# A change to a kernel

A Trainium2 kernel in raw Bass. Each change is traced through the code before it is run; then its result is given, and at the end why.

## The inputs

From the reference program:

~~~python
D_MODEL = 1024
BATCH = 1
SEQ = 2048
DEPTH = 2
DEC_BATCH = 8
DEC_SEQ = 16
PAST_LEN = 128
CHUNK = 64
N_PAST_CHUNKS = 8
PAST_BAND = N_PAST_CHUNKS * CHUNK
BAND = (N_PAST_CHUNKS + 1) * CHUNK
MIX_WIDTH = 3 * D_MODEL // 4
X_WIDTH = D_MODEL // 4
D_INNER = MIX_WIDTH + X_WIDTH
HD_A = 64
H_A = MIX_WIDTH // HD_A
REL_CLIP = 128
DK_B = 128
DV_B = 128
H_B = MIX_WIDTH // DK_B
H_X = 4
HD_X = X_WIDTH // H_X
N_MEM = 256
N_MIXERS = 2
N_A = (DEPTH + 1) // 2
N_B = DEPTH // 2
D_PROJ = 3 * MIX_WIDTH + X_WIDTH + D_INNER
EPS = 1e-6
NEG = -1e30
F32 = jnp.float32
kernel_name = 'hybrid_streaming_encoder_step'
_drawn_inputs = setup_inputs
def setup_inputs(seed: int = 0) -> dict:
    key = jax.random.key(seed)
    ks = jax.random.split(key, 18)
    band_len = min(PAST_BAND, PAST_LEN)
    def nrm(k, shape, s=1.0):
        return s * jax.random.normal(k, shape, F32)
    return {
        'x_prompt': nrm(ks[0], (BATCH, SEQ, D_MODEL)),
        'x_sample': nrm(ks[1], (DEC_BATCH, DEC_SEQ, D_MODEL)),
        'cache_a_k': nrm(ks[2], (N_A, DEC_BATCH, band_len, H_A, HD_A)),
        'cache_a_v': nrm(ks[3], (N_A, DEC_BATCH, band_len, H_A, HD_A)),
        'state_b': nrm(ks[4], (N_B, DEC_BATCH, H_B, DK_B, DV_B), 0.3),
        'cache_mem_k': nrm(ks[5], (DEPTH, DEC_BATCH, N_MEM, H_X, HD_X)),
        'cache_mem_v': nrm(ks[6], (DEPTH, DEC_BATCH, N_MEM, H_X, HD_X)),
        'mem_prompt': nrm(ks[7], (BATCH, N_MEM, D_MODEL)),
        'ln_g': 1.0 + nrm(ks[8], (DEPTH, D_MODEL), 0.02),
        'w_in': nrm(ks[9], (DEPTH, D_MODEL, D_PROJ), D_MODEL ** -0.5),
        'w_out': nrm(ks[10], (DEPTH, D_INNER, D_MODEL), D_INNER ** -0.5),
        'rel_bias_table': nrm(ks[11], (N_A, H_A, 2 * REL_CLIP + 1), 0.5),
        'lower_bounds': nrm(ks[12], (N_B, MIX_WIDTH)),
        'hgrn_norm_g': 1.0 + nrm(ks[13], (N_B, MIX_WIDTH), 0.02),
        'mem_norm_g': 1.0 + nrm(ks[14], (DEPTH, D_MODEL), 0.02),
        'w_mem_kv': nrm(ks[15], (DEPTH, D_MODEL, 2 * X_WIDTH), D_MODEL ** -0.5),
        'final_g': 1.0 + nrm(ks[16], (D_MODEL,), 0.02),
    }
def setup_inputs(seed=0):
    import zlib
    import numpy as np
    out = dict(_drawn_inputs(seed))
    spreads = {}
    factors = {'hgrn_norm_g': 6.024, 'mem_norm_g': 2.773, 'final_g': 2.858}
    for name, (base, spread) in spreads.items():
        noise = np.random.default_rng([zlib.crc32(name.encode()), seed]).standard_normal(out[name].shape)
        drawn = base * np.exp(spread * noise) if base else spread * noise
        out[name] = __import__('jax').numpy.asarray(drawn.astype(out[name].dtype))
    for name, factor in factors.items():
        out[name] = (out[name] * factor).astype(out[name].dtype)
    return out
~~~

## The kernel

This version passes the check below. Parts that the changes do not touch are left out, as marked.

~~~python
from contextlib import ExitStack
import concourse.bass as bass
from concourse import mybir
F32 = mybir.dt.float32
F32R = mybir.dt.float32r
U32 = mybir.dt.uint32
ALU = mybir.AluOpType
ACT = mybir.ActivationFunctionType
AX_X = mybir.AxisListType.X
P = 128
D = 1024
KD = D // P
SEQ = 2048
NT = SEQ // P
TS = NT
# ... lines 16 to 20 left out
HX = 4
NMEM = 256
# ... lines 23 to 28 left out
DEPTH = 2
BIG = 1e30
GQ, GK, GV, GX, GG = 0, MG, 2 * MG, 3 * MG, 3 * MG + 2
HALF, SHALF = 2 * P, P // 2
# ... lines 33 to 42 left out
def kept(step):
    p, c, _ = place(step)
# ... lines 45 to 52 left out
def wait(eng, sem, value):
    if not (isinstance(value, int) and value <= 0):
        eng.wait_ge(sem, value)
def counted(eng, value):
    return value if isinstance(value, int) else eng.to_reg(value)
def sweep(eng, first, last, per, body):
    n = (last - first) // per
    for r in range(min(per, last - first)):
        body(first + r, r)
    if n > 1:
        with eng.Fori(1, n) as i:
            for r in range(per):
# ... lines 65 to 70 stand in the diff
    def __enter__(self):
        return self
    def __call__(self, name):
        self.held.append(self.ctx.enter_context(self.nc.semaphore(name)))
        return self.held[-1]
    def software(self, name):
        return self._software.enter_context(self.nc.semaphore(name))
    def __exit__(self, *error):
        if error[0] is None:
            with self.nc.Block() as block:
                @block.gpsimd
                def _(pool):
# ... lines 83 to 85 left out
    def ranges(self):
        numbers = sorted(s.num for s in self.held)
        first = [n for n in numbers if n - 1 not in numbers]
        last = [n for n in numbers if n + 1 not in numbers]
        return [range(a, b + 1) for a, b in zip(first, last)]
class Ahead:
    def __init__(self, sem, name):
        self.sem, self.loads = sem(name), []
# ... lines 94 to 96 left out
    def wait(self, eng):
        eng.wait_ge(self.sem, 16 * len(self.loads))
class Keep:
# ... lines 100 to 106 left out
    def widen(self, eng, ext, ext_row, h):
        eng.wait_ge(self.s_row, 16)
        eng.dma_start(ext[h:h + 1], ext_row[h:h + 1].unsqueeze(1).to_broadcast([1, P, 768])).then_inc(self.s_ext, 16)
class Early:
    COUNT, TILES = 5, [TS, 0, 1, 2, 3]
    def __init__(self, nc, sem, sb_far, small, w_in, neg_half):
        x4 = sb_far("np_x4", [P, 4, D])
        self.x = [sb_far("np_xs", [P, D])[:]] + [x4[:, i] for i in range(4)]
        self.first = Ahead(sem, "pj1_first0")
        self.first.buf = sb_far("pj1_wraw0", [P, KD, 2 * P])
        self.first.loads = [(self.first.buf[:], w_in[1].rearrange("(k p) (c n) -> c p k n", p=P, n=2 * P)[ORDER[0]])]
        self.junk = sb_far("np_junk", [P, D], mybir.dt.bfloat16)
        self.ss, self.ms, self.rs = small
        self.neg_half = neg_half
        self.s_in = [sem(f"np_in{i}") for i in range(self.COUNT)]
        self.s_sq, self.s_ms, self.s_rs, self.s_xn = (sem(f"np_{n}") for n in ("sq", "ms", "rs", "xn"))
        self.s_ko, self.s_last = sem("pb_ko"), sem("pb_last")
    def square(self, nc, act, t):
        act.wait_ge(self.s_in[t], 16)
        wait(act, self.s_sq, t)
        nc.scalar.activation(self.junk[:], self.x[t], ACT.Square, accum_out=self.ss[:, t:t + 1]).then_inc(self.s_sq, 1)
# ... lines 128 to 130 left out
    def root(self, nc, pool, t):
        pool.wait_ge(self.s_ms, t + 1)
        nc.gpsimd.tensor_tensor(self.rs[:, t:t + 1], self.ms[:, t:t + 1], self.neg_half[:, 0:1], ALU.pow).then_inc(self.s_rs, 1)
    def scale(self, nc, dve, t):
        dve.wait_ge(self.s_rs, t + 1)
        nc.vector.tensor_scalar(self.x[t], self.x[t], self.rs[:, t:t + 1], None, ALU.mult).then_inc(self.s_xn, 1)
# ... lines 137 to 141 left out
class Opening:
    RING = 5
    SWIDE = 2 * P + P
    def __init__(self, sem, sb, far):
# ... lines 146 to 149 left out
        sb("pb_hold1", [P, (KD - 1) * D + MG * self.RING * P])
        self.vring = sb("pb_v", [P, self.RING, MIX])
# ... lines 152 to 156 left out
        self.HELD = self.RING * MIX + 2 * KD * P + MG * P + 2 * P + MG * P + KD * P
        self.vspare = self.vring[:, 1:self.RING].rearrange("p s c -> p (s c)").rearrange("p (i b n) -> p i b n", i=3, n=P)
        self.s_ldq, self.s_ldv, self.s_ldg = (sem(f"pb_{n}0") for n in ("ldq", "ldv", "ldg"))
        self.s_raw, self.s_val = ([sem(f"pb_{n}{i}") for i in range(3)] for n in ("raw", "val"))
# ... lines 161 to 165 left out
    def fill(self, sp, v, b):
# ... lines 167 to 169 left out
        half = slice(b % 2 * P, (b % 2 + 1) * P)
        new = slice(2 * P + b * SL, 2 * P + (b + 1) * SL)
        for part, at in ((half, 511), (new, 639)):
# ... lines 173 to 181 left out
        for at, to, src, done in ((0, self.raw[0], part(mk, 0, 0), self.s_raw[0]), (1, self.raw[1], part(mk, 0, 1), self.s_raw[0]),
                                  (2, self.vspare[:, 0], part(mv, 0, 0), self.s_val[0]),
                                  (3, self.vspare[:, 1], part(mv, 0, 1), self.s_val[0]),
                                  (4, self.late[0], part(mk, 1, 0), self.s_raw[1]), (5, self.late[1], part(mk, 1, 1), self.s_raw[1]),
                                  (6, self.vspare[:, 2], part(mv, 1, 0), self.s_val[1]),
                                  (7, self.q[:], cols(GQ, MG), self.s_ldq), (8, self.xq[:], cols(GX, 2), self.s_ldq),
# ... lines 188 to 193 left out
class Sample:
    STEPS = 4
    def __init__(self, sem, sb, far):
        self.ins = sb("sm_in", [P, 4, MIX])
# ... lines 198 to 219 left out
    def step(self, nc, dve, i):
# ... lines 221 to 232 left out
        nc.vector.tensor_tensor(self.tm[2 * m].unsqueeze(2), tot[:, :, 0], tot[:, :, 1], ALU.mult).then_inc(self.s_st, 1)
# ... lines 234 to 242 left out
class Halves:
# ... lines 244 to 247 left out
    def __init__(self, nc, sem, l):
        self.nc, self.l = nc, l
        self.sum, self.hi, self.lo = {}, {}, {}
        self.s_raw, self.s_hi, self.s_lo, self.s_add = (sem(f"x{l}_{n}") for n in ("raw", "hi", "lo", "add"))
# ... lines 252 to 284 left out
    def high(self, nc, act, p, j):
        if j in self.SUMS:
            act.wait_ge(self.s_add, 5 * p + self.MADE[min(p, 1)][j])
        nc.scalar.copy(self.of(self.hi, p, j), self.source(p, j)).then_inc(self.s_hi, 1)
# ... lines 289 to 292 left out
class Terms:
# ... lines 294 to 297 left out
    def __init__(self, sem, l, w_in, tsum):
# ... lines 299 to 301 left out
        self.raw, self.first = [], []
        self.hi, self.lo, self.sum = {}, {}, {}
        self.s_w = [sem.software(f"pj{l}_w{i}") for i in range(2)]
        self.s_dve, self.s_pool, self.s_hi, self.s_lo, self.s_mm, self.s_free = (
            sem(f"pj{l}_{n}") for n in ("wdve", "wpool", "wh", "wl", "mm", "free"))
# ... lines 307 to 324 left out
    def loaded(self, eng, c):
        if c < 2:
            self.first[c].wait(eng)
# ... lines 328 to 340 left out
    def add(self, nc, eng, step):
        _, c, j = place(step)
# ... lines 343 to 348 left out
        on.tensor_tensor(self.sum[j][:], self.raw_of(c, a), self.raw_of(c, b), op).then_inc(done, 1)
    def keep(self, sp, step):
        _, c, j = place(step)
# ... lines 352 to 358 left out
    def fetch(self, sp, step):
        p, _, j = place(step)
# ... lines 361 to 364 left out
        sp.dma_start(self.sum[j][:], self.tsum[c, j]).then_inc(self.s_tld[j], 16)
    def high(self, nc, act, step):
        p, c, j = place(step)
        wait(act, self.s_mm, step - TERMS + 1)
        if p > 0:
            act.wait_ge(self.s_tld[j], 16 * ((p - 1) * (WPAIRS - 1) + c))
        elif j in self.PLAIN:
            self.loaded(act, c)
        else:
            self.summed(act, c, j)
        nc.scalar.mul(self.hi[j][:], self.source(step), scale_of(column(step // TERMS), self.l)).then_inc(self.s_hi, 1)
# ... lines 376 to 382 left out
class Room:
    WIDE = 2 * (HALF + SHALF)
# ... lines 385 to 391 left out
        self.ss, self.ms, self.rs = (sb(f"pj{l}_{n}", [P, 4 * (PASSES - 1)]) for n in ("ss", "ms", "rs"))
class Chain:
    def __init__(self, eng, sem):
        self.eng, self.sem, self.n = eng, sem, 0
# ... lines 396 to 399 left out
def hybrid_encoder(nc, x_prompt, x_sample, cache_a_k, cache_a_v, state_b, cache_mem_k, cache_mem_v, mem_prompt,
# ... lines 401 to 404 left out
    with top, nc.allow_non_contiguous_dma(reason="channel vectors onto partitions, and the small bias table"):
# ... lines 406 to 421 left out
        ident = sb("ident", [P, P])
        g_ln = sb("g_ln", [P, 2, KD])
        g_mem = sb("g_mem", [P, 2, KD])
# ... lines 425 to 435 left out
        def x_of(t):
            return xs_t if isinstance(t, int) and t == TS else xp_t[t]
# ... lines 438 to 460 left out
        with Semaphores(nc, software) as sem3, ExitStack() as memory:
            with ExitStack() as outer:
                with Semaphores(nc, software) as sem1:
# ... lines 464 to 470 left out
                    with ExitStack() as ctx:
# ... lines 472 to 483 left out
                        w.raws(early.first.buf, early.first)
# ... lines 485 to 507 left out
def begin(nc, sem, sb_in, ps_in, v, x, w, x_of, keep):
    ident, g_ln, g_mem, g_hgrn, lb, lb1 = (v[n] for n in ("ident", "g_ln", "g_mem", "g_hgrn", "lb", "lb1"))
    neg_half, seqmask, mem_kT, mem_v, ext_row = (v[n] for n in ("neg_half", "seqmask", "mem_kT", "mem_v", "ext_row"))
    extv, kv, s_row, s_out = keep.extv, keep.kv, keep.s_row, keep.s_out
    RING, PIECES, PER = 5, 8, 2
    order = ["m0", "m1", TS, 0, 1, 2, 3]
    S_ALL = len(order)
    s_in = [sem(f"bg_in{i}") for i in range(S_ALL)]
    HELD = [0, 1, 2, 3, 0, 1, 0, 1]
    s_wkv = [sem(f"bg_wkv{i}") for i in range(4)]
# ... lines 518 to 523 stand in the diff
        return isinstance(order[s], str)
    def mem_before(s):
        return sum(is_mem(i) for i in range(s))
    def mem_rows(s):
# ... lines 528 to 537 stand in the diff
        gall = sb("bg_gall", [44, P])
        tab = sb("bg_tab", [HA, 2 * CLIP + 1])
        xt = [sb(f"bg_x{i}", [P, D]) for i in range(RING)]
        sq = sb("bg_sq", [P, D], mybir.dt.bfloat16)
        wkv = [sb(f"bg_wkvb{i}", [P, 2, 2 * XW]) for i in range(2)] + keep.wkv
        ss, ms, rs = (sb(f"bg_{n}", [P, S_ALL]) for n in ("ss", "ms", "rs"))
        xT = [sb(f"bg_xT{l}", [P, KD, NMEM]) for l in range(DEPTH)]
        lbraw, lbd, lbe, lbr = (sb(f"bg_{n}", [P, MG]) for n in ("lbraw", "lbd", "lbex", "lbr"))
        TP = [[ps(f"bg_tp{i}{h}", [P, 512]) for h in range(2)] for i in range(2)]
        KV = [ps(f"bg_kv{i}", [P, 512]) for i in range(4)]
        with nc.Block() as block:
            @block.sync
            def _(sp):
                def load(s):
                    if s >= RING:
                        sp.wait_ge(s_tp, 2 * (s - RING) + 2)
                    if is_mem(s):
                        t = mem_rows(s)
                        src = v["mem_prompt"][0, t * P:(t + 1) * P]
                    else:
                        src = x_of(order[s])
                    sp.dma_start(xt[s % RING][:], src).then_inc(s_in[s], 16)
                def piece(j):
                    l, c = divmod(j, PIECES // DEPTH)
                    if j >= 4:
                        sp.wait_ge(s_piece, j - 3 if j < 6 else j - 1)
# ... lines 564 to 584 left out
                w.first[0].issue(sp)
# ... lines 586 to 589 left out
                sp.wait_ge(s_piece, 4)
                w.first[1].issue(sp)
# ... lines 592 to 598 left out
            def _(act):
                at = 0
                for src, n in ((v["ln_g"], DEPTH * KD), (v["mem_norm_g"], DEPTH * KD), (v["hgrn_norm_g"], MG),
                               (v["lower_bounds"], MG)):
                    act.dma_start(gall[at:at + n], src.rearrange("l (k p) -> (l k) p", p=P)).then_inc(s_gall, 16)
                    at += n
                act.dma_start(tab[:], v["rel_bias_table"][0]).then_inc(s_tab, 16)
                def square(s):
                    act.wait_ge(s_in[s], 16)
# ... lines 608 to 616 stand in the diff
                        nc.scalar.copy(mem_kT[:, l, :, t * P:(t + 1) * P],
# ... lines 618 to 640 stand in the diff
            @block.gpsimd
            def _(pool):
                link = Chain(pool, c_pool)
                link(nc.gpsimd.memset(ident[:], 0.0))
                link(nc.gpsimd.affine_select(out=ident[:], in_=ident[:], compare_op=ALU.not_equal, fill=1.0,
                                             base=0, pattern=[[-1, P]], channel_multiplier=1))
                link(nc.gpsimd.memset(neg_half[:], -0.5))
                link(nc.gpsimd.memset(seqmask[:], 1.0))
                link(nc.gpsimd.affine_select(out=seqmask[:], in_=seqmask[:], compare_op=ALU.is_ge, fill=0.0,
# ... lines 650 to 652 left out
                for s in range(S_ALL):
                    pool.wait_ge(s_ms, s + 1)
                    nc.gpsimd.tensor_tensor(rs[:, s:s + 1], ms[:, s:s + 1], neg_half[:, 0:1], ALU.pow).then_inc(s_rs, 1)
            @block.vector
            def _(dve):
# ... lines 658 to 661 left out
                def scale(s):
                    dve.wait_ge(s_rs, s + 1)
                    nc.vector.tensor_scalar(xt[s % RING][:], xt[s % RING][:], rs[:, s:s + 1], None, ALU.mult).then_inc(s_xn, 1)
# ... lines 665 to 672 left out
                scale(0)
                dve.wait_ge(s_turn, 1)
                at = 0
                for dst, n in ((g_ln[:].rearrange("p l k -> p (l k)"), DEPTH * KD),
                               (g_mem[:].rearrange("p l k -> p (l k)"), DEPTH * KD), (g_hgrn[:], MG), (lbraw[:], MG)):
                    ins = nc.vector.tensor_copy(dst, KV[0][:, at:at + n])
                    at += n
                ins.then_inc(s_gt, 1)
                dve.wait_ge(s_gt, 1)
                nc.vector.tensor_tensor(lbd[:], lbraw[:], lbraw[:], ALU.subtract).then_inc(s_lbx, 1)
# ... lines 683 to 701 stand in the diff
                            if order[s] == TS:
                                for i, at in enumerate((0, HALF)):
                                    nc.vector.tensor_tensor(x.raw0[h, i][:, :, at:at + SHALF], turned[:, :, i * SHALF:(i + 1) * SHALF],
                                                            gain.to_broadcast([P, 4, SHALF]), ALU.mult).then_inc(x.s_raw, 1)
                            else:
                                i, at = order[s] // 2, order[s] % 2 * P + (SHALF if order[s] < 2 else 0)
                                nc.vector.tensor_tensor(x.raw0[h, i][:, :, at:at + P], turned, gain.to_broadcast([P, 4, P]), ALU.mult
# ... lines 709 to 721 stand in the diff
                    w.add(nc, dve, j)
                for j in range(TERMS):
                    x.low(nc, dve, 0, j)
                for j in range(4):
                    w.low(nc, dve, j)
                dve.wait_ge(s_kvev, 2)
                nc.vector.tensor_copy(mem_v[:, 0], kv[:, 0:2, XW:2 * XW])
                dve.wait_ge(s_kvev, 4)
                nc.vector.tensor_copy(mem_v[:, 1], kv[:, 2:4, XW:2 * XW])
# ... lines 731 to 742 stand in the diff
                        if k % 4 == 3:
                            ins.then_inc(s_tp, 1)
                def product(n):
                    j, r = divmod(n, 4)
                    l, c = divmod(j, PIECES // DEPTH)
                    t, kk = divmod(r, 2)
                    k = c * PER + kk
# ... lines 750 to 760 stand in the diff
                        pe.wait_ge(s_kvev, i + 1)
                        for g in range(2):
# ... lines 763 to 768 stand in the diff
                    tile(s)
                    for n in share(s):
                        if n == 0:
# ... lines 772 to 778 stand in the diff
    s_cp, s_cb, s_sig, s_post = (sem(f"pj{l}_{n}") for n in ("cp", "cb", "sig", "post"))
    s_mm = w.s_mm
    s_st = samp.s_store if l else opening.s_st
    s_st2 = samp.s_store2 if l else None
    s_rawa = sem(f"pj{l}_rawa")
    s_in = [sem.software(f"pj{l}_in{i}") for i in range(2)]
    s_sq, s_ms, s_rs, s_xn, s_tp = (sem(f"pj{l}_{n}") for n in ("sq", "ms", "rs", "xn", "tp"))
    TURNS = [(0, 0), (1, 0), (2, 0), (0, 1), (3, 1), (4, 1), (3, 0), (4, 0), (1, 1), (2, 1)]
    ON_ACT = [(2, 0), (4, 1), (4, 0), (2, 1)]
    LOWS = {5: 1, 6: 3, 8: 0, 10: 2, 12: 4, 13: 5, 14: 6}
    if l:
        x.evacuated = 8
    RAWS, TURNED = x.evacuated, len(TURNS) * l
    lb, lb1 = v["lb"], v["lb1"]
    def place_of(i):
        at = (i - 1) % 2 * P + (SHALF if i < 3 else 0)
# ... lines 795 to 802 left out
    def before(q):
        return sum(2 * each(i) for i in range(q))
    def each(q):
        return COUNT[kind_of(q)]
    def rank(q):
        return sum(each(i) > 0 for i in range(q))
    def older(q):
        return max([i for i in range(q) if each(i)], default=0)
    def gates_stored(q, b):
        return 16 * sum(1 + 2 * (i < WPAIRS) for i in range(q) if kind_of(i) == forget and rank(i) % 2 == b)
    NOUT, LATER = (3, 13) if l else (2, 11)
    def stored(q):
        return 16 * sum(1 + 2 * (i < WPAIRS) for i in range(q % NOUT, q + 1, NOUT))
    with ExitStack() as ctx:
# ... lines 817 to 825 left out
        WIDE, nat, out, sig, junk, ss, ms, rs = (
            room.WIDE, room.nat, room.out, room.sig, room.junk, room.ss, room.ms, room.rs)
# ... lines 828 to 831 left out
        TP = ps(f"pj{l}_tp", [P, 512])
        SPACE = [B76[:, 0], B76[:, 1], B1[:], B52[:, 1], B4[:], B52[:, 0], TP[:], B3[:]]
        BANK = [B1[:], B52[:, 1], B4[:], B52[:, 0], B3[:], B76[:, 1], B76[:, 0]]
        def halves(q, row, h, step):
            p = q // WPAIRS
            n = x.width(p)
            at = SHALF if p else 0
            return bass.AP(out[q % NOUT][:].tensor, row * WIDE + (HALF + SHALF if h else at),
                           [[2 * WIDE, P], [WIDE * (step != "across") + (HALF + SHALF - at) * (step != "down"), 2], [1, n]])
        def half(q, row, h):
            return halves(q, row, h, "down")[:, 0]
        def twice(a, n):
            return a.unsqueeze(1).to_broadcast([P, 2, n])
        def row_of(q, row):
            p = q // WPAIRS
            return slice(0, WIDE) if p == 0 else slice(SHALF, SHALF + 2 * HALF)
# ... lines 848 to 853 left out
        with nc.Block() as block:
            @block.sync
            def _(sp):
# ... lines 857 to 866 left out
                def place_in(to, buf, p, s_done):
                    sp.dma_start(to[:, :, 2 * HALF * p:2 * HALF * (p + 1)].rearrange("g p n -> p g n"),
                                 buf[:, :, SHALF:SHALF + 2 * HALF]).then_inc(s_done, 16)
# ... lines 870 to 873 left out
                def load_sample(c, j):
                    tok = slice(SEQ, NTOK)
                    if (c, j) == (1, 2):
# ... lines 877 to 881 left out
                        sp.wait_ge(s_tp, TURNED + 2 * TILES)
# ... lines 883 to 932 left out
            def _(pool):
# ... lines 934 to 943 left out
                def load_tile(i):
                    if i == 0 and l:
                        pool.wait_ge(s_tp, TURNED)
                    wait(pool, s_tp, TURNED + 2 * (i - 1) if i > 1 else 0)
# ... lines 948 to 952 left out
                for t in range(ALL):
# ... lines 954 to 957 left out
                    if l == 0 and (p, c, j) == (PASSES - 1, 4, 0):
                        pool.wait_ge(s_rs, TILES)
                        pool.wait_ge(s_xn, TILES)
# ... lines 961 to 964 left out
                    if p < PASSES - 1:
                        if (c, j) in ((0, 3), (1, 3), (3, 3), (5, 3)):
                            load_tile(4 * p + (c + 1) // 2)
                        if c in (1, 3, 5, 7) and j == 4:
                            i = 4 * p + c // 2
                            pool.wait_ge(s_ms, i + 1)
                            nc.gpsimd.tensor_tensor(rs[:, i:i + 1], ms[:, i:i + 1], neg_half[:, 0:1], ALU.pow).then_inc(s_rs, 1)
            @block.scalar
            def _(act):
                def copy(step):
# ... lines 975 to 981 left out
                    else:
                        row, h = (1, 0) if j == 1 else (0, 1)
                        nc.scalar.copy(half(q, row, h), BANK[j][:, 0:n]).then_inc(s_cp, 1)
                def sigmoid(q, row):
# ... lines 986 to 992 left out
                    else:
                        nc.scalar.activation(sig[:, row, cols], out[q % NOUT][:, row, cols], ACT.Sigmoid, scale=-1.0).then_inc(s_sig, 1)
                        act.wait_ge(s_sig, before(q) + 2 * (1 - row) + 1)
                        nc.scalar.activation(out[q % NOUT][:, row, cols], out[q % NOUT][:, row, cols], ACT.Sigmoid).then_inc(s_sig, 1)
                def square(i):
                    act.wait_ge(s_in[i % 2], 16 * (i // 2 + 1))
                    wait(act, s_sq, i)
                    nc.scalar.activation(junk[:], nat[i % 2][:], ACT.Square, accum_out=ss[:, i:i + 1]).then_inc(s_sq, 1)
                def evacuate(i, kh):
                    p, r = divmod(i, 4)
                    act.wait_ge(s_tp, TURNED + 2 * i + kh + 1)
                    act.wait_ge(x.s_lo, TERMS * (p + 1))
                    for k in range(4):
                        ins = nc.scalar.mul(x.raw[kh, r // 2][:, k, (r % 2) * P:(r % 2 + 1) * P], TP[:, k * P:(k + 1) * P],
                                            g_ln[:, l, 4 * kh + k:4 * kh + k + 1])
                        ins.then_inc(x.s_raw, 1) if k == 3 else None
                def first_half(n):
                    i, kh = TURNS[n]
                    act.wait_ge(s_tp, n + 1)
# ... lines 1012 to 1018 left out
                else:
# ... lines 1020 to 1023 left out
                    act.wait_ge(s_rawa, len(ON_ACT))
# ... lines 1025 to 1060 left out
            def _(dve):
# ... lines 1062 to 1091 left out
                def first_half(n):
                    i, kh = TURNS[n]
                    dve.wait_ge(s_tp, n + 1)
                    turned = SPACE[n % 8].rearrange("p (k n) -> p k n", n=P)
                    gain = g_ln[:, l, 4 * kh:4 * kh + 4].unsqueeze(2)
                    if i == 0:
                        for h, at in enumerate((0, HALF)):
                            nc.vector.tensor_tensor(x.raw0[kh, h][:, :, at:at + SHALF], turned[:, :, h * SHALF:(h + 1) * SHALF],
                                                    gain.to_broadcast([P, 4, SHALF]), ALU.mult).then_inc(x.s_raw, 1)
                    else:
                        nc.vector.tensor_tensor(x.raw0[kh, (i - 1) // 2][:, :, place_of(i)], turned, gain.to_broadcast([P, 4, P]), ALU.mult
                                                ).then_inc(x.s_raw, 1)
# ... lines 1104 to 1111 left out
                else:
# ... lines 1113 to 1115 left out
                    dve.wait_ge(x.s_raw, 6)
# ... lines 1117 to 1122 left out
                    dve.wait_ge(x.s_raw, 8)
                    dve.wait_ge(s_rawa, len(ON_ACT))
# ... lines 1125 to 1129 left out
                for t in range(ALL + 2 * TERMS):
# ... lines 1131 to 1150 left out
                    if p < PASSES - 1:
# ... lines 1152 to 1155 left out
                        if c in (1, 3, 5, 7) and j == 6:
                            dve.wait_ge(s_rs, i + 1)
                            nc.vector.tensor_scalar(nat[i % 2][:], nat[i % 2][:], rs[:, i:i + 1], None, ALU.mult).then_inc(s_xn, 1)
                        for at, term in (((9, 4), 0), ((10, 0), 6), ((10, 5), 2), ((11, 5), 5), ((12, 1), 4)):
                            if (c, j) == at:
                                dve.wait_ge(x.s_raw, RAWS + 8 * (p + 1))
# ... lines 1162 to 1178 left out
            def _(pe):
                def turn(i, kh):
                    pe.wait_ge(s_xn, i + 1)
                    if i or kh:
                        pe.wait_ge(x.s_raw, RAWS + 2 * i + kh)
                    elif l:
                        pe.wait_ge(x.s_raw, RAWS)
                        pe.wait_ge(s_rawa, len(ON_ACT))
# ... lines 1187 to 1189 left out
                    ins.then_inc(s_tp, 1)
                def first_turn(n):
                    i, kh = TURNS[n]
                    pe.wait_ge(early.s_xn, i + 1)
                    if n == 8:
                        pe.wait_ge(x.s_raw, 2)
                    if n == 9:
                        pe.wait_ge(x.s_raw, 3)
# ... lines 1198 to 1200 left out
                    ins.then_inc(s_tp, 1)
# ... lines 1202 to 1204 left out
                for step in range(ALL):
# ... lines 1206 to 1214 left out
                    else:
                        if not kept(step):
                            pe.wait_ge(w.s_lo, made(step) - w.whole)
                        if c == (w.whole // TERMS if p == 0 else 0):
                            pe.wait_ge(x.s_lo, TERMS * p + (list(LOWS.values()).index(j) if l and p == 0 else j) + 1)
# ... lines 1220 to 1265 left out
def sample_mix(nc, sem, sb_in, sb_far_in, ps_in, v, o_s, woh, wol, wor, samp, ahead):
    ident, proj, seqmask, neg_half = v["ident"], v["proj"], v["seqmask"], v["neg_half"]
# ... lines 1268 to 1276 left out
    s_sc, s_mn, s_exp, s_xt, s_xp, s_pv = (sem(f"sm_{n}") for n in ("sc", "mn", "exp", "xt", "xp", "pv"))
    s_qz, s_kz, s_o, s_kv, s_dec, s_new = (sem(f"sm_{n}") for n in ("qz", "kz", "o", "kv", "dec", "new"))
    s_sq, s_ms, s_rs, s_rx, s_wh, s_wl, s_wlp = (sem(f"sm_{n}") for n in ("sq", "ms", "rs", "rx", "wh", "wl", "wlp"))
    with ExitStack() as ctx:
# ... lines 1281 to 1292 left out
        ssq, ms, rs = (sb(f"sm_{n}", [P, MG]) for n in ("ssq", "ms", "rs"))
# ... lines 1294 to 1305 left out
        TP = [ps(f"sm_TP{i}", [P, 512]) for i in range(2)]
# ... lines 1307 to 1317 left out
        with nc.Block() as block:
            @block.sync
            def _(sp):
# ... lines 1321 to 1340 left out
            def _(pool):
# ... lines 1342 to 1372 left out
                nc.gpsimd.tensor_tensor(rs[:], ms[:], neg_half[:, 0:MG], ALU.pow).then_inc(s_rs, 1)
# ... lines 1374 to 1376 left out
            def _(pe):
# ... lines 1378 to 1428 left out
                def values(u):
                    pe.wait_ge(s_xp, u + 1)
                    if u == 0:
                        pe.wait_ge(s_lvals, 16)
                    col = MIX + u * HD
                    for qd in range(QUADS):
                        rows = slice(QR * qd, QR * (qd + 1))
                        for i in range(4):
                            ins = nc.tensor.matmul(OB[rows, col:col + HD], pt[u][:, i * P + QR * qd:i * P + QR * (qd + 1)],
                                                   vals[:, 4 * qd + i, u * HD:(u + 1) * HD], start=(i == 0), stop=(i == 3))
                    ins.then_inc(s_pv, 1)
# ... lines 1440 to 1502 left out
            def _(dve):
# ... lines 1504 to 1521 left out
                def spread_keys(h):
                    wait(dve, s_kv, h - 1)
                    nc.vector.tensor_tensor(kz[h % 2][:], knat[:, h * P:(h + 1) * P].unsqueeze(1).to_broadcast([P, 2, P]),
                                            ind[:].unsqueeze(2).to_broadcast([P, 2, P]), ALU.mult).then_inc(s_kz, 1)
# ... lines 1526 to 1577 left out
                dve.wait_ge(s_rs, 1)
# ... lines 1579 to 1583 left out
            def _(act):
                def keys_copy(b):
                    act.wait_ge(s_kt, b + 1)
                    nc.scalar.copy(kT[b // 4][:, :, 2 * P * (b % 4):2 * P * (b % 4 + 1)], TP[b % 2][:].rearrange("p (g n) -> p g n", g=2)).then_inc(s_ke, 1)
                def six_copy(dst, s_turned, s_done):
                    act.wait_ge(s_turned, 1)
                    for c in range(2):
                        nc.scalar.copy(dst[:, 384 * c:384 * c + 384], TP[c][:, 0:384]).then_inc(s_done, 1)
# ... lines 1592 to 1595 left out
                def probs(u):
                    act.wait_ge(s_xt, u + 1)
                    nc.scalar.copy(pt[u][:], TP[u % 2][:]).then_inc(s_xp, 1)
# ... lines 1599 to 1603 left out
                def square(h):
                    act.wait_ge(s_o, 4 if h < 4 else MG)
                    if h >= 4:
                        act.wait_ge(s_pv, HX)
                    wait(act, s_sq, h)
                    nc.scalar.activation(junk[:], OB[:, h * P:(h + 1) * P], ACT.Square, accum_out=ssq[:, h:h + 1]).then_inc(s_sq, 1)
# ... lines 1610 to 1638 left out
def prompt_band(nc, l, sem, sb_in, sb_far_in, ps_in, v, early, opening):
    ident, proj, mem_kT, mem_v, seqmask = (v[n] for n in ("ident", "proj", "mem_kT", "mem_v", "seqmask"))
    PAIRS, RING, LOW = KD, Opening.RING, 3
# ... lines 1642 to 1646 left out
    s_sc, s_min, s_exp, s_rs, s_tp, s_eva, s_evd, s_pv, s_gr = (
# ... lines 1648 to 1654 left out
    s_raw = opening.s_raw + [sem(f"pb_raw{i}") for i in range(3, PAIRS)]
# ... lines 1656 to 1661 left out
    with ExitStack() as ctx:
# ... lines 1663 to 1682 left out
        xt = [sb(f"pb_x{i}", [P, D]) for i in range(2)]
# ... lines 1684 to 1688 left out
        rs = sb("pb_rs", [P, 4])
# ... lines 1690 to 1696 left out
        SC, TP = [six[:, 0], six[:, 1]], six[:, 2]
# ... lines 1698 to 1755 left out
        with nc.Block() as block:
            @block.sync
            def _(sp):
# ... lines 1759 to 1875 left out
            def _(pool):
# ... lines 1877 to 1909 left out
            def _(pe):
# ... lines 1911 to 2040 left out
                def values(u):
                    T, p = step(u)
                    n = tiles_of(T, p)
                    pe.wait_ge(s_eva, 2 * u + 2)
                    pe.wait_ge(s_evd, 2 * u + 2)
                    if p % 4 == 0:
                        wait(pe, s_y, 2 * T + p // 4)
                    if T == 0:
                        values_sample(p).then_inc(s_pv, 1)
                        return
                    slot = slice(p % 4 * P, (p % 4 + 1) * P)
                    for i in range(n):
                        for h in range(2):
                            rows = slice(HD * h, HD * h + HD)
                            if is_cross(T, p):
                                c = 2 * (p - MG) + h
                                val = mem_v[:, l, i, c * HD:(c + 1) * HD]
                            else:
                                val = vring[:, (T + 1 - n + i) % RING, (2 * p + h) * HD:(2 * p + h + 1) * HD]
                            ins = nc.tensor.matmul(OB[rows, slot], val, pt[u % 2][h][:, i * P:(i + 1) * P],
                                                   start=(i == 0), stop=(i == n - 1))
                    ins.then_inc(s_pv, 1)
# ... lines 2063 to 2084 left out
                def project(job, first, last):
                    for n in range(first, last):
                        c, part = divmod(n, 3)
                        half, k = divmod(c, KD)
# ... lines 2089 to 2147 left out
            def _(dve):
# ... lines 2149 to 2172 left out
                def high(u, h):
                    T, p = step(u)
                    n = tiles_of(T, p)
                    low = low_of(n)
                    dve.wait_ge(s_tp, 2 * u + h + 1)
                    if h:
                        wait(dve, s_gr, u - 1)
                    width = (n - low + h) * P
                    if width:
                        ins = nc.vector.tensor_copy(pt[u % 2][h][:, low * P:low * P + width], turned_to(u, h)[:, 512:512 + width])
                    else:
                        ins = nc.vector.memset(pt[u % 2][h][:, BAND:BAND + 1], 0.0)
                    ins.then_inc(s_evd, 1)
# ... lines 2186 to 2299 left out
            def _(act):
# ... lines 2301 to 2395 left out
def prompt_hgrn(nc, l, sem, sb_in, ps_in, v, o_s, woh, wol, wor, ahead):
    ident, proj, mem_kT, mem_v, neg_half = (v[n] for n in ("ident", "proj", "mem_kT", "mem_v", "neg_half"))
# ... lines 2398 to 2408 left out
    s_hv, s_sq, s_ms, s_rs, s_o, s_ot, s_y, s_yh, s_yl = (
        sem(f"hg_{n}") for n in ("hv", "sq", "ms", "rs", "o", "ot", "y", "yh", "yl"))
    s_op, s_xadd, s_fsq, s_fms, s_frs, s_out = (sem(f"hg_{n}") for n in ("op", "xadd", "fsq", "fms", "frs", "out"))
    s_xs, s_mn, s_exp, s_inv, s_rb, s_xt, s_xa, s_xd, s_pv, s_gm = (
        sem(f"hg_{n}") for n in ("xs", "mn", "exp", "inv", "rb", "xt", "xa", "xd", "pv", "gm"))
    with ExitStack() as ctx:
# ... lines 2415 to 2425 left out
        xt = [sb(f"hg_x{i}", [P, D]) for i in range(2)]
        se = sb("hg_se", [P, HX * NMEM])
        pt = sb("hg_pt", [P, HX * NMEM])
        mn, tot, rs = (sb(f"hg_{n}", [P, HX]) for n in ("mn", "tot", "rs"))
# ... lines 2430 to 2438 left out
        SC = [ps(f"hg_SC{i}", [P, 512]) for i in range(3)]
        TP = ps("hg_TP", [P, 1024])
# ... lines 2441 to 2460 left out
        def bank(t, what):
# ... lines 2462 to 2466 left out
        with nc.Block() as block:
            @block.sync
            def _(sp):
# ... lines 2470 to 2504 left out
            def _(pool):
# ... lines 2506 to 2554 left out
            def _(pe):
# ... lines 2556 to 2621 left out
                def project(job, first, last):
                    for c in range(first, last):
                        half, s = divmod(c, KD)
# ... lines 2625 to 2745 left out
            def _(dve):
# ... lines 2747 to 2914 left out
            def _(act):
# ... lines 2916 to 2924 left out
                def values(t):
                    act.wait_ge(s_tv, t + 1)
                    nc.scalar.copy(inat[t % 2][:, 0:384], TP[:, 0:384]).then_inc(s_ia, 1)
                    nc.scalar.copy(inat[t % 2][:, 384:MIX], TP[:, 512:896]).then_inc(s_id, 1)
# ... lines 2929 to 3029 left out
~~~

## The check

Each version is built for the chip and then run in the instruction-level simulator with its race detector on. The run must end, and the outputs must be finite and agree with the reference within bounds. A version can fail by a data race, a semaphore race, a deadlock, NaN or inf, wrong values, a read of memory that it has not written, or a refusal by the build. The simulator fills memory that was never written with NaN and refuses most reads of bytes that still belong to an earlier tile. The race detector takes semaphore waits and drains, with what follows from them, as order. Queue order serves between TensorE's matmuls and transposes, except in the row-tile case below; on another engine it does not order a compute instruction's write after an earlier compute instruction's read, whatever the distance. It also counts as data races, when nothing orders them, two engines on one PSUM bank and 32-partition quadrant, reads included; two matmuls from different row tiles of one tiling mode into one bank and quadrant; and two Pool instructions in which different Q7 cores both read or both write the same 16 partitions, the cores being counted from each operand's start partition. A wait on an engine's compute instruction covers its earlier compute instructions. Most reads of SBUF or PSUM bytes last written under another tensor's name are refused, padding included.

## Change 1, to the kernel above

~~~diff
--- before.py
+++ after.py
@@ -65,6 +65,9 @@
                 body(i * per + (first + r), r)
     for r in range(n * per if n else last - first, last - first):
         body(first + r, r % per)
+def keep_going(nc, bank, ident, n):
+    for _ in range(n):
+        nc.tensor.transpose(bank[:, 0:P], ident[:], ident[:])
 class Semaphores:
     def __init__(self, nc, software):
         self.nc, self.held, self.ctx, self._software = nc, [], ExitStack(), software
@@ -518,6 +521,7 @@
     s_gall, s_tab, s_const, s_turn, s_cols, s_extv, s_gt = (
         sem(f"bg_{n}") for n in ("gall", "tab", "const", "turn", "cols", "extv", "gt"))
     s_sq, s_ms, s_rs, s_xn, s_tp, s_xT = (sem(f"bg_{n}") for n in ("sq", "ms", "rs", "xn", "tp", "xT"))
+    s_xa, s_xTa, s_half, s_kv0 = (sem(f"bg_{n}") for n in ("xa", "xTa", "half", "kv0"))
     s_piece, s_kvev, s_kt, s_lbx, s_lbe, c_pool, c_dve = (
         sem(f"bg_{n}") for n in ("piece", "kvev", "kt", "lbx", "lbe", "cpool", "cdve"))
     def is_mem(s):
@@ -528,10 +532,13 @@
         return int(order[s][1])
     LAST = S_ALL - 1
     def share(s):
-        at = max(0, 2 * (s - 1))
-        return range(at, 4 * PIECES if s == LAST else at + 2 if s >= 1 else at)
+        first = [0, 0, 2, 4, 6, 7, 8, 4 * PIECES]
+        return range(first[s], first[s + 1])
+    ON_ACT = 4
     def raws_before(s):
-        return sum(4 if order[i] == TS else 2 for i in range(s) if not is_mem(i))
+        return sum(4 if order[i] == TS else 1 for i in range(s) if not is_mem(i))
+    def halves_before(s):
+        return sum(not isinstance(order[i], str) and order[i] != TS for i in range(s))
     x.evacuated = raws_before(S_ALL)
     with ExitStack() as ctx:
         sb, ps = sb_in(ctx), ps_in(ctx)
@@ -608,9 +615,30 @@
                     wait(act, s_sq, s)
                     nc.scalar.activation(sq[:], xt[s % RING][:], ACT.Square, accum_out=ss[:, s:s + 1]).then_inc(s_sq, 1)
                 def values(l):
-                    act.wait_ge(s_piece, PIECES // DEPTH * (l + 1))
                     for t in range(2):
+                        if t:
+                            act.wait_ge(s_piece, PIECES // DEPTH * (l + 1))
+                        else:
+                            act.wait_ge(s_kv0, l + 1)
                         nc.scalar.copy(kv[:, 2 * l + t], KV[2 * l + t][:]).then_inc(s_kvev, 1)
+                def scale(s):
+                    act.wait_ge(s_rs, s + 1)
+                    nc.scalar.mul(xt[s % RING][:], xt[s % RING][:], rs[:, s:s + 1]).then_inc(s_xa, 1)
+                def second_rows(s):
+                    t = mem_rows(s)
+                    act.wait_ge(s_gt, 1)
+                    act.wait_ge(s_tp, 2 * s + 2)
+                    for l in range(DEPTH):
+                        for k in range(4):
+                            ins = nc.scalar.mul(xT[l][:, 4 + k, t * P:(t + 1) * P], TP[s % 2][1][:, k * P:(k + 1) * P],
+                                                g_mem[:, l, 4 + k:5 + k])
+                    ins.then_inc(s_xTa, 1)
+                def second_half(s):
+                    i, at = order[s] // 2, order[s] % 2 * P + (SHALF if order[s] < 2 else 0)
+                    act.wait_ge(s_tp, 2 * s + 2)
+                    for k in range(4):
+                        ins = nc.scalar.mul(x.raw0[1, i][:, k, at:at + P], TP[s % 2][1][:, k * P:(k + 1) * P], g_ln[:, 0, 4 + k:5 + k])
+                    ins.then_inc(s_half, 1)
                 def keys(l):
                     act.wait_ge(s_kt, l + 1)
                     for t in range(2):
@@ -618,23 +646,35 @@
                                        KV[2 * l + t][:, 0:2 * P].rearrange("p (g n) -> p g n", n=P))
                 square(0)
                 square(1)
-                for s in range(S_ALL):
-                    if s + 2 < S_ALL:
-                        square(s + 2)
-                    if s == 3:
-                        act.wait_ge(s_lbx, 1)
-                        nc.scalar.activation(lbe[:], lbd[:], ACT.Exp).then_inc(s_lbe, 1)
-                    if s == LAST:
-                        act.wait_ge(x.s_raw, x.evacuated)
-                        for j in range(4):
-                            x.high(nc, act, 0, j)
-                            w.high(nc, act, j)
-                            if j == 0:
-                                values(0)
-                        x.high(nc, act, 0, 4)
-                        x.high(nc, act, 0, 5)
-                        x.high(nc, act, 0, 6)
-                        w.high(nc, act, 4)
+                square(2)
+                second_rows(0)
+                square(3)
+                square(4)
+                second_rows(1)
+                square(5)
+                square(6)
+                scale(4)
+                second_half(3)
+                scale(5)
+                second_half(4)
+                scale(6)
+                second_half(5)
+                act.wait_ge(s_lbx, 1)
+                nc.scalar.activation(lbe[:], lbd[:], ACT.Exp).then_inc(s_lbe, 1)
+                second_half(6)
+                act.wait_ge(x.s_raw, x.evacuated)
+                act.wait_ge(s_half, halves_before(S_ALL))
+                for j in range(4):
+                    x.high(nc, act, 0, j)
+                w.high(nc, act, 0)
+                x.high(nc, act, 0, 4)
+                w.high(nc, act, 1)
+                x.high(nc, act, 0, 5)
+                x.high(nc, act, 0, 6)
+                w.high(nc, act, 2)
+                values(0)
+                w.high(nc, act, 3)
+                w.high(nc, act, 4)
                 keys(0)
                 values(1)
                 keys(1)
@@ -683,19 +723,17 @@
                 for s in range(S_ALL):
                     if s + 2 < S_ALL:
                         mean(s + 2)
-                    if s + 1 < S_ALL:
+                    if s + 1 < ON_ACT:
                         scale(s + 1)
                     if is_mem(s):
                         t = mem_rows(s)
-                        for h in range(2):
-                            dve.wait_ge(s_tp, 2 * s + h + 1)
-                            for l in range(DEPTH):
-                                nc.vector.tensor_tensor(xT[l][:, 4 * h:4 * h + 4, t * P:(t + 1) * P],
-                                                        TP[s % 2][h][:].rearrange("p (k n) -> p k n", n=P),
-                                                        g_mem[:, l, 4 * h:4 * h + 4].unsqueeze(2).to_broadcast([P, 4, P]),
-                                                        ALU.mult).then_inc(s_xT, 1)
+                        dve.wait_ge(s_tp, 2 * s + 1)
+                        for l in range(DEPTH):
+                            nc.vector.tensor_tensor(xT[l][:, 0:4, t * P:(t + 1) * P],
+                                                    TP[s % 2][0][:].rearrange("p (k n) -> p k n", n=P),
+                                                    g_mem[:, l, 0:4].unsqueeze(2).to_broadcast([P, 4, P]), ALU.mult).then_inc(s_xT, 1)
                     else:
-                        for h in range(2):
+                        for h in range(2 if order[s] == TS else 1):
                             dve.wait_ge(s_tp, 2 * s + h + 1)
                             turned = TP[s % 2][h][:].rearrange("p (k n) -> p k n", n=P)
                             gain = g_ln[:, 0, 4 * h:4 * h + 4].unsqueeze(2)
@@ -709,13 +747,14 @@
                                                         ).then_inc(x.s_raw, 1)
                     if s == 2:
                         bias_row()
-                    if s == 4:
+                    if s == LAST:
                         dve.wait_ge(s_lbe, 1)
                         link(nc.vector.reciprocal(lbr[:], lbe[:]))
                         link(nc.vector.tensor_tensor(lb[:], lbe[:], lbr[:], ALU.mult))
                         link(nc.vector.tensor_tensor(lb[:], lb[:], lb[:], ALU.subtract))
                         nc.vector.tensor_scalar(lb1[:], lb[:], -1.0, 1.0, ALU.mult, ALU.add)
                 dve.wait_ge(x.s_raw, x.evacuated)
+                dve.wait_ge(s_half, halves_before(S_ALL))
                 for j in (0, 2, 4, 5, 6):
                     x.add(nc, dve, 0, j)
                 for j in w.ON_DVE:
@@ -731,12 +770,17 @@
             @block.tensor
             def _(pe):
                 def tile(s):
-                    pe.wait_ge(s_xn, s + 1)
+                    if s < ON_ACT:
+                        pe.wait_ge(s_xn, s + 1)
+                    else:
+                        pe.wait_ge(s_xa, s - ON_ACT + 1)
                     if s >= 2:
                         if is_mem(s - 2):
-                            pe.wait_ge(s_xT, 4 * mem_before(s - 2) + 4)
+                            pe.wait_ge(s_xT, 2 * mem_before(s - 2) + 2)
+                            pe.wait_ge(s_xTa, mem_before(s - 2) + 1)
                         else:
                             pe.wait_ge(x.s_raw, raws_before(s - 1))
+                            wait(pe, s_half, halves_before(s - 1))
                     for k in range(KD):
                         ins = nc.tensor.transpose(TP[s % 2][k // 4][:, (k % 4) * P:(k % 4 + 1) * P],
                                                   xt[s % RING][:, k * P:(k + 1) * P], ident[:])
@@ -750,11 +794,15 @@
                     if r == 0:
                         pe.wait_ge(s_wkv[HELD[j]], 16 * HELD[:j + 1].count(HELD[j]))
                     if j == 0 and kk == 0:
-                        pe.wait_ge(s_xT, 4 * t + 4)
+                        pe.wait_ge(s_xT, 2 * t + 2)
+                    if j == 2 and kk == 0:
+                        pe.wait_ge(s_xTa, t + 1)
                     ins = nc.tensor.matmul(KV[2 * l + t][:], xT[l][:, k, t * P:(t + 1) * P], wkv[HELD[j]][:, kk],
                                            start=(k == 0), stop=(k == KD - 1))
                     if r == 3:
                         ins.then_inc(s_piece, 1)
+                    elif t == 0 and k == KD - 1:
+                        ins.then_inc(s_kv0, 1)
                 def keys(l):
                     for t in range(2):
                         i = 2 * l + t
@@ -763,6 +811,7 @@
                             ins = nc.tensor.transpose(KV[i][:, g * P:(g + 1) * P], kv[:, i, g * P:(g + 1) * P], ident[:])
                     ins.then_inc(s_kt, 1)
                 pe.wait_ge(c_pool, 2)
+                keep_going(nc, KV[1], ident, 22)
                 pe.wait_ge(s_gall, 64)
                 nc.tensor.transpose(KV[0][:, 0:44], gall[:], ident[0:44, 0:44]).then_inc(s_turn, 1)
                 for s in range(S_ALL):
@@ -772,7 +821,10 @@
                             pe.wait_ge(s_gt, 1)
                         product(n)
                 keys(0)
+                pe.wait_ge(s_half, halves_before(S_ALL))
+                keep_going(nc, TP[0][1], ident, 5)
                 keys(1)
+                keep_going(nc, TP[0][1], ident, 8)
 def project(nc, l, sem, ps_in, v, x, w, x_of, proj, keep, room, early, samp, opening):
     ident, g_ln, neg_half = v["ident"], v["g_ln"], v["neg_half"]
     ALL, TILES = PASSES * STEPS, 4 * (PASSES - 1)
~~~

### Trace

1. The diff, hunk by hunk.
- `keep_going`: n transposes of `ident` into columns 0:P of a given bank, no semaphore.
- Four semaphores: `s_xa, s_xTa, s_half, s_kv0`.
- `share` becomes a table, `ON_ACT = 4`; `raws_before` counts 1 per prompt tile; `halves_before` is new.
- ACT: `values` waits on `s_kv0` for t=0; new `scale`, `second_rows`, `second_half`; the loop is unrolled and the high parts reordered.
- DVE: scales only tiles 0 to 3; takes bank h=0 only, except for TS; the `lb` arithmetic moves from s=4 to s=6; a wait on `s_half` is added.
- PE: `tile` and `product` waits change; `s_kv0` is incremented; `keep_going` writes KV[1] (22), then TP[0][1] (5 and 8).

2. `share`: `first = [0, 0, 2, 4, 6, 7, 8, 32]`. The ranges are s=0 empty, s=1 0–1, s=2 2–3, s=3 4–5, s=4 6, s=5 7, s=6 8–31. All 32 products occur once and in order; index s+1=7 exists.

3. Do products find their rows of xT? n=0 is j=0, t=0, kk=0 and waits `s_xT` ≥ 2; n=2 is t=1 and waits 4. DVE increments twice per memory tile, once per layer, for k 0–3. k=4 first occurs at j=2, where `pe.wait_ge(s_xTa, t + 1)` stands for kk=0 of each t. `second_rows` increments after both layers, so j=6 (l=1, k=4) is covered by the earlier PE waits. Complete.

4. `s_kv0`: `elif t == 0 and k == KD - 1` holds at j=3 and j=7, r=1, where r is not 3. That gives 1 and 2, matching `l + 1`, on the last accumulating matmul of KV[2l]. While ACT copies KV[0], PE may write KV[1]: another bank, since each tile is 512 fp32. For t=1 `s_piece` ≥ 4(l+1) remains.

5. Reuse of TP banks. TP[0] is used by s=0,2,4,6 and TP[1] by 1,3,5.
- tile(2): `s_xT` ≥ 2 and `s_xTa` ≥ 1. tile(3): 4 and 2. Both readers are covered.
- tile(4) follows TS: `raws_before(3)` = 4, `halves_before(3)` = 0, skipped by `wait`. TS has both halves on DVE, four increments.
- tile(5): raws 5, halves 1. tile(6): raws 6, halves 2.
DVE and ACT read TP[..][0] and TP[..][1] at the same time, which are separate banks. The Trainium skill's collision rule is per bank and quadrant, so no conflict arises.

6. Scaling on ACT. `scale(4)` waits `s_rs` ≥ 5, which follows Pool, `s_ms`, and the square of that tile, so both the read by `square` and the arrival of the DMA precede the in-place write. `s_xa` counts 1,2,3 for tiles 4,5,6, as `s - ON_ACT + 1` says. xt[0] and xt[1] are reloaded by `load(5)` and `load(6)` after `s_tp` 2 and 4, after the PE reads of tiles 0 and 1. The `[P, 1]` scale operand is the form already used in `evacuate`.

7. Can the new ACT order deadlock? DVE's mean(2) precedes scale(1) and needs square(2), now issued before `second_rows(0)`. `second_rows(0)` needs `s_gt` (DVE after scale(0), `s_turn`) and tile(0), which needs scale(0) only.
Then squares 3 and 4 feed mean(3) and mean(4); scale(2) and scale(3) follow on DVE at s=1,2. `second_rows(1)` needs `s_tp` 4: tile(1), scale(1).
Squares 5 and 6 need the loads after `s_tp` 2 and 4. scale(4) needs mean(4) at DVE s=2; tile(3) needs scale(3) there and `s_xTa` 2, already made. `second_half(3)` needs `s_tp` 8. scale(5) needs mean(5) at DVE s=3, scale(6) needs mean(6) at s=4, which comes before DVE's own wait on tile(4).
tile(6) needs halves 2, from `second_half(4)`, before scale(6)'s successor. Exp precedes `second_half(6)`; DVE at s=6 waits `s_lbe`, and nothing ACT needs for Exp depends on that. No cycle.

8. SP against the later products: `piece(5)` waits `s_piece` ≥ 2, now made by n=7 after tile(5) rather than after tile(4). Would that block `load(5)`? Only if `piece(5)` were issued ahead of it; lines 564–584, which give the order, are left out, so this stays undecided. `piece(4)` needs n=3 at s=2, as before.

9. `raw0` halves. `second_half` uses the same i and `at` as DVE, writing k 4–7 into `raw0[1, i]`. `s_half` ends at 4 = `halves_before(7)`; `x.s_raw` ends at 4+4=8 = `x.evacuated`. ACT and DVE wait on both before high parts and sums; ACT's wait on its own semaphore orders its own write and read. In `project` `RAWS, TURNED = x.evacuated, len(TURNS) * l` takes the new 8 for l=0, so later thresholds shift by the same amount.
`g_ln` and `g_mem` reach ACT through `s_gt`.

10. Reordered tail on ACT. x.high runs 0–6 and w.high 0–4, each in the old internal order, so counters on `s_hi` mean the same. DVE issues its x sums and `w.add` before x.low, so the sums that ACT's highs wait for come first. values(0) needs products 12–15, independent of w.high. keys(0) on PE needs `s_kvev` 2, and keys(1) needs 4, made by values(1) after ACT keys(0); `s_kt` 1 precedes it.

11. `keep_going`. `pe.wait_ge(c_pool, 2)` precedes the first use, so `ident` is written. KV[1] is later restarted by `start=(k == 0)`; per the Trainium skill that clears the whole bank's bits and overwrites, so leftovers vanish. TP[0][1] had readers at s=0, 2 (DVE), 4 and 6; `s_half` ≥ 4 covers ACT's last, tile(4)'s wait covers DVE's. The shapes are fp32 128×128 in one bank.
Do the eight trailing, unsignalled writes race with the next block? The final `mem_kT` copies on ACT and `mem_v` copies on DVE also end the block without increments and are read in later blocks, so the block's end has to order them already.

12. `lb` moved to s=6: its chain stays after `bias_row` at s=2, so chain counts keep their order. `lbe` is ready through `s_lbe`; past this arithmetic, the printed lines take up `lb` in `project`.

13. Weighing. No fault appears in the printed lines. The remaining risks are the hidden SP order around `piece(5)` and the count of semaphores, whose total cannot be formed. The riskiest new access is PE's filler in TP[0][1] after ACT's last read, closed by `pe.wait_ge(s_half, halves_before(S_ALL))`. The forecast is that the version passes.

Verdict before the run: it passes the check (chance of passing: 87 in 100).

### Result

The version passed the check.

## Why change 1 passed

A near version failed with a data race:

~~~text
PsumBankConflict: PSUM bank conflict (core 0): Activation READ(bg_tp00) and the earlier DVE READ(bg_tp00) both use PSUM bank 0, partitions 0-31, and nothing orders them: the earlier instruction is DVE instruction #11 and engine Activation is only synchronized with DVE instructions through #7.
Prior Instruction I-261 : DVE TensorTensor wait:S[bg_tp]>=1 out=[dt.float32@bg_xT0_set:[[2048, 128], [256, 4], [1, 128]]] in=[dt.float32@bg_tp00_set:[[512, 128], [1, 512]], dt.float32@g_mem_set:[[16, 128], [1, 4], [0, 128]]] op=AluOpType.mult  update:S[bg_xT]++1
[cut]
~~~

From that version to this one (the hunks that bear on the fault; 3 others are left out):

~~~diff
--- before.py
+++ after.py
@@ -625,13 +625,13 @@
                     act.wait_ge(s_rs, s + 1)
                     nc.scalar.mul(xt[s % RING][:], xt[s % RING][:], rs[:, s:s + 1]).then_inc(s_xa, 1)
-                def second_layer(s):
+                def second_rows(s):
                     t = mem_rows(s)
                     act.wait_ge(s_gt, 1)
-                    for h in range(2):
-                        act.wait_ge(s_tp, 2 * s + h + 1)
+                    act.wait_ge(s_tp, 2 * s + 2)
+                    for l in range(DEPTH):
                         for k in range(4):
-                            ins = nc.scalar.mul(xT[1][:, 4 * h + k, t * P:(t + 1) * P], TP[s % 2][h][:, k * P:(k + 1) * P],
-                                                g_mem[:, 1, 4 * h + k:4 * h + k + 1])
-                        ins.then_inc(s_xTa, 1)
+                            ins = nc.scalar.mul(xT[l][:, 4 + k, t * P:(t + 1) * P], TP[s % 2][1][:, k * P:(k + 1) * P],
+                                                g_mem[:, l, 4 + k:5 + k])
+                    ins.then_inc(s_xTa, 1)
                 def second_half(s):
                     i, at = order[s] // 2, order[s] % 2 * P + (SHALF if order[s] < 2 else 0)
@@ -728,10 +728,9 @@
                     if is_mem(s):
                         t = mem_rows(s)
-                        for h in range(2):
-                            dve.wait_ge(s_tp, 2 * s + h + 1)
-                            nc.vector.tensor_tensor(xT[0][:, 4 * h:4 * h + 4, t * P:(t + 1) * P],
-                                                    TP[s % 2][h][:].rearrange("p (k n) -> p k n", n=P),
-                                                    g_mem[:, 0, 4 * h:4 * h + 4].unsqueeze(2).to_broadcast([P, 4, P]),
-                                                    ALU.mult).then_inc(s_xT, 1)
+                        dve.wait_ge(s_tp, 2 * s + 1)
+                        for l in range(DEPTH):
+                            nc.vector.tensor_tensor(xT[l][:, 0:4, t * P:(t + 1) * P],
+                                                    TP[s % 2][0][:].rearrange("p (k n) -> p k n", n=P),
+                                                    g_mem[:, l, 0:4].unsqueeze(2).to_broadcast([P, 4, P]), ALU.mult).then_inc(s_xT, 1)
                     else:
                         for h in range(2 if order[s] == TS else 1):
~~~

The easiest place to break is the evacuation of a memory tile, which the change splits between ACT and DVE. Both engines are released by `s_tp` increments from PE; ACT also waits on DVE's earlier `s_gt`, but neither waits for the other's read of the tile.

The split holds because it goes by bank. DVE reads only `TP[s % 2][0]`, while `second_rows` reads `TP[s % 2][1][:, k * P:(k + 1) * P]`. Each of these is a `[P, 512]` fp32 tile, 2048 bytes per partition, so one bank.

The near version split by layer instead. ACT's `second_layer` and DVE's loop both ran `for h in range(2)` and both read `TP[s % 2][h]` after the same `s_tp` value. The message names that pair: an Activation read and DVE TensorTensor I-261, both of `bg_tp00`, in bank 0, partitions 0-31. ACT was ordered only through DVE instruction #7, and the read is #11.

The deciding rule is that two engines may not use one bank and 32-partition quadrant unordered, two reads included. The message applies it, and the Trainium skill's PSUM page reports the same for ScalarE and VectorE reads on trn2. Before the change DVE alone read these banks for both layers.

PE's reuse of the bank pair is held by `s_xT` and `s_xTa` together.

The trace in hindsight. Step 5 decided it: it set DVE on `TP[..][0]` and ACT on `TP[..][1]`, named separate banks as the reason, and recounted the waits for tiles 2 to 6 (4 raws with 0 halves, 5 with 1, 6 with 2). Step 13 ranked the filler in `TP[0][1]` as riskier than this split, although the near run failed at the split.

Step 8 left open whether `piece(5)` comes ahead of `load(5)` in unprinted SP lines; the pass settles that this version does not deadlock. The semaphore total left open in step 13 also fits. Step 11's claim that the block's end orders the last eight transposes was inferred from the unsignalled `mem_kT` and `mem_v` copies; the pass agrees.

To carry over. When PSUM evacuation is divided between ScalarE and VectorE, check that the division falls on bank or 32-partition quadrant boundaries, or that the two engines are ordered, as by a semaphore, because two unordered reads of one bank and quadrant already conflict.
